# A change to a kernel

A Trainium2 kernel in raw Bass. Each change is traced through the code before it is run; then its result is given, and at the end why.

## The inputs

From the reference program:

~~~python
D_MODEL = 2048
BATCH = 1
SEQ = 256
DEPTH = 1
MEM_LEN = 256
NORM_EPS = 1e-6
DA_HEADS = 8
DA_QK_DIM = 64
DA_V_DIM = 2 * DA_QK_DIM
DA_WIDTH = DA_HEADS * DA_V_DIM
Q_BLOCK = 128
HG_HEADS = 8
HG_DK = 128
HG_DV = 128
HG_WIDTH = HG_HEADS * HG_DV
HG_CHUNK = 64
MIX_WIDTH = DA_WIDTH + HG_WIDTH
DA_Q_COLS = DA_HEADS * 2 * DA_QK_DIM
DA_K_COLS = DA_HEADS * 2 * DA_QK_DIM
DA_V_COLS = DA_WIDTH
HG_KEY_COLS = HG_HEADS * HG_DK
HG_VAL_COLS = HG_HEADS * HG_DV
IN_SIZES = (DA_Q_COLS, DA_K_COLS, DA_V_COLS, HG_KEY_COLS, HG_KEY_COLS, HG_VAL_COLS, HG_VAL_COLS)
IN_COLS = sum(IN_SIZES)
IN_SPLITS = tuple(int(v) for v in np.cumsum(IN_SIZES)[:-1])
REL_BUCKETS = 32
REL_MAX_DIST = 128
CX_HEADS = 4
CX_HEAD_DIM = 128
CX_WIDTH = CX_HEADS * CX_HEAD_DIM
FFN_HIDDEN = ((8 * D_MODEL // 3 + 255) // 256) * 256
N_MIXERS = 2
N_HEADS = 16
HEAD_DIM = 128
N_KV_GROUPS = 4
HEADS_PER_GROUP = N_HEADS // N_KV_GROUPS
CMP_BLOCK = 32
CMP_STRIDE = 16
CMP_HIDDEN = 2 * HEAD_DIM
def setup_inputs(seed=0):
    out = dict(first_inputs(seed))
    for name, value in second_inputs(seed + 1).items():
        if name != "x":
            out[name + "_2"] = value
    return out
def setup_inputs(seed=0):
    import zlib
    import numpy as np
    out = dict(_drawn_inputs(seed))
    spreads = {}
    factors = {'mix_post_g': 3.448,
     'cross_pre_g': 4.381,
     'cross_post_g': 4.263,
     'mem_norm_g': 2.83,
     'ffn_pre_g': 3.685,
     'ffn_post_g': 5.279,
     'da_subln_g': 4.14,
     'hg_onorm_g': 5.927,
     'rel_bias_2': 3.511,
     'mix_norm_g_2': 8.0,
     'ffn_norm_g_2': 6.915,
     'final_norm_g_2': 7.747,
     'cmp_pos_k_2': 8.0,
     'cmp_pos_v_2': 10.162}
    for name, (base, spread) in spreads.items():
        noise = np.random.default_rng([zlib.crc32(name.encode()), seed]).standard_normal(out[name].shape)
        drawn = base * np.exp(spread * noise) if base else spread * noise
        out[name] = __import__('jax').numpy.asarray(drawn.astype(out[name].dtype))
    for name, factor in factors.items():
        out[name] = (out[name] * factor).astype(out[name].dtype)
    return out
~~~

## The kernel

This version passes the check below. Parts that the changes do not touch are left out, as marked.

~~~python
from contextlib import ExitStack
import concourse.bass as bass
from concourse import mybir
F32 = mybir.dt.float32
F32R = mybir.dt.float32r
ALU = mybir.AluOpType
ACT = mybir.ActivationFunctionType
X = mybir.AxisListType.X
P = 128
D = 2048
T = 2
S = T * P
NB = 512
HB = 256
SLOTS = 4
UE = 1024
# ... lines 17 to 19 left out
Q_DA, K_DA, V_DA, F_HG, Q_HG, I_HG, G_HG = (1024 * n for n in range(7))
# ... lines 21 to 25 left out
CX_W = 512
# ... lines 27 to 64 left out
def build(nc, a, out):
    ctx = ExitStack()
    with ctx:
# ... lines 68 to 80 left out
        y_a = at("y_a", [P, 8, T, HB], o_al)
        junk_a = at("junk_a", [P, 2, T, NB], o_ah)
# ... lines 83 to 91 left out
        junk_r = at("junk_r", [P, 2, T, NB], o_r)
        junk_x = at("junk_x", [P, T, D], o_r + 16384)
        y_r = at("y_r", [P, 8, T, HB], o_r + 57344)
# ... lines 95 to 119 left out
        qx = at("qx", [P, T, CX_W], o); o += 4096
# ... lines 121 to 131 left out
        p2 = at("p2", [P, T, IN2], o_r)
# ... lines 133 to 207 left out
        gemms = {
            "in1f": spec(a["w_in"], 8, 2), "in1g": spec(a["w_in"], 8, 2), "in1q": spec(a["w_in"], 8, 4), "in1b": spec(a["w_in"], 8, 6),
            "ckv": spec(a["w_ckv"], 8, 2), "out1h": spec(a["w_out"], 4, 4), "out1": spec(a["w_out"], 4, 4),
            "cq": spec(a["w_cq"], 8, 1), "co": spec(a["w_co"], 2, 4),
            "ff1": spec(a["w_ffn_in"], 8, 22), "fo1": spec(a["w_ffn_out"], 22, 4),
            "in2c": spec(a["nsa_w_in_2"], 8, 2), "in2k": spec(a["nsa_w_in_2"], 8, 4), "cmp": {"units": 20, "chunks": 0},
            "in2q": spec(a["nsa_w_in_2"], 8, 1), "in2r": spec(a["nsa_w_in_2"], 8, 3),
            "out2": spec(a["nsa_w_out_2"], 8, 4),
            "ff2": spec(a["ffn_w_in_2"], 8, 22), "fo2": spec(a["ffn_w_out_2"], 22, 4),
        }
        at_unit, at_pair = 0, [0, 0]
        for name, s in gemms.items():
            s["u0"], s["pair0"] = at_unit, list(at_pair)
# ... lines 221 to 223 left out
            elif name in ("out1h", "in2r"):
# ... lines 225 to 242 left out
        def act_unit(act, cyc, j, n=UE):
            act.wait_ge(raw_full[j % SLOTS], (cyc + j // SLOTS) * 16 + 16)
            act.wait_ge(unit_used, (cyc + j // SLOTS) * SLOTS + j % SLOTS + 1)
            nc.scalar.activation(wh[:, j % SLOTS, 0:n], raw[:, j % SLOTS, 0:n], ACT.Copy).then_inc(hi_done, 1)
        def dve_unit(dve, cyc, j, n=UE):
            dve.wait_ge(hi_done, (cyc + j // SLOTS) * SLOTS + j % SLOTS + 1)
            nc.vector.tensor_tensor(wl[:, j % SLOTS, 0:n], raw[:, j % SLOTS, 0:n],
                                    wh[:, j % SLOTS, 0:n].bitcast(F32), ALU.subtract).then_inc(lo_done, 1)
# ... lines 251 to 262 left out
            ins.then_inc(unit_used, 1)
        def used(s, chunk):
            return SLOTS + s["u0"] + s["units"] * (chunk + 1)
        def cyc_of(s, i):
            return s["u0"] // SLOTS + i * (2 * s["units"] // SLOTS)
        def sp_gemm(sp, name, col=lambda c: c * NB):
            s = gemms[name]
            def body(i, chunks, first):
                for j in range(chunks * s["units"]):
# ... lines 272 to 278 stand in the diff
                for j in range(chunks * s["units"]):
                    if not (first and j < done):
                        act_unit(act, cyc_of(s, i), j)
                    if first and turn:
                        act_lead_in(act, turn, j)
                    if first and held and j == late:
                        held()
                    if first and j in also:
                        also[j]()
                    if j == late and not first:
                        evac(i, -1)
                    if j == s["units"] + late:
                        evac(i, 0)
                if first and turn:
# ... lines 293 to 298 stand in the diff
        def ahead(unit, eng, name, n=AHEAD):
            for j in range(n):
                unit(eng, gemms[name]["u0"] // SLOTS, j)
        def act_copy_out(act, name, dst, norm=None):
            s = gemms[name]
            def evac(i, c):
                chunk = 2 * i + c
                act.wait_ge(unit_used, used(s, chunk))
                if norm is None:
                    nc.scalar.activation(dst(chunk), g[:, 2 * (c % 2):2 * (c % 2) + 2, :], ACT.Copy)\
                      .then_inc(pair_free[c % 2], 1)
                    return
                act.wait_ge(rstd_done, NORM[norm] + 1)
                for t in range(T):
                    ins = nc.scalar.activation(dst(chunk)[:, t, :], g[:, 2 * (c % 2) + t, :], ACT.Copy,
                                               scale=rstd(norm)[:, t:t + 1])
                ins.then_inc(pair_free[c % 2], 1)
            return evac
        def act_squares_out(act, name, post, junk):
            s = gemms[name]
            def evac(i, c):
                chunk = 2 * i + c
                act.wait_ge(unit_used, used(s, chunk))
                for t in range(T):
                    nc.scalar.activation(junk[:, c % 2, t, :], g[:, 2 * (c % 2) + t, :], ACT.Square,
                                         accum_out=ss8[:, t, bass.ds(chunk, 1)]).then_inc(ss_done, 1)
            return evac
        def act_squares_x(act, name, junk):
            s = gemms[name]
            def evac(i, c):
                chunk = 2 * i + c
                act.wait_ge(pair_free[c % 2], s["pair0"][c % 2] + i + (2 if c >= 0 else 1))
                for t in range(T):
# ... lines 332 to 338 stand in the diff
                if first and turn:
                    dve_add_block(dve, turn, 0)
                for j in range(chunks * s["units"]):
                    if not (first and j < done):
                        dve_unit(dve, cyc_of(s, i), j)
                    if first and turn:
                        dve_lead_in(dve, turn, j)
                    if first and j in also:
                        also[j]()
                    if evac and j == late and not first:
                        evac(i, -1)
                    if evac and j == s["units"] + late:
                        evac(i, 0)
# ... lines 352 to 357 stand in the diff
            s = gemms[name]
            def evac(i, c, last=False):
                chunk = 2 * i + c
                dve.wait_ge(ss_done, SS[post] + T * chunk + T)
                if last:
                    link_d(dve, nc.vector.tensor_reduce(ss_y, ss8, X, ALU.add))
                    nc.vector.tensor_scalar(ss_y, ss_y, 1.0 / D, EPS, ALU.mult, ALU.add).then_inc(var_done, 1)
                dve.wait_ge(gb_in, 16 * gains)
                nc.vector.tensor_tensor(y[:, bass.ds(2 * chunk, 2), :, :],
                                        g[:, 2 * (c % 2):2 * (c % 2) + 2, :].rearrange("p t (b n) -> p b t n", b=2),
                                        g_b[:, bass.ds(chunk * NB, NB)].rearrange("p (b o n) -> p b o n", b=2, o=1)
                                        .broadcast_to([P, 2, T, HB]), ALU.mult).then_inc(pair_free[c % 2], 1)
                if last:
                    dve_rstd(dve, post)
                    dve.wait_ge(pair_free[0], s["pair0"][0] + s["chunks"] // 2 + 1)
                    dve.wait_ge(pair_free[1], s["pair0"][1] + s["chunks"] // 2 + 1)
            return evac
        def half_of_mixer(chunk):
            return p1[:, :, bass.ds(chunk * NB + Q_HG, NB)]
        def act_squares_y(act, name, y, junk):
            s = gemms[name]
            def evac(i, c):
                chunk = 2 * i + c
                act.wait_ge(pair_free[c % 2], s["pair0"][c % 2] + i + (2 if c >= 0 else 1))
                for t in range(T):
                    nc.scalar.activation(junk[:, c % 2, t, :].rearrange("p (b n) -> p b n", b=2),
                                         y[:, bass.ds(2 * chunk, 2), t, :], ACT.Square,
                                         accum_out=ss8[:, t, bass.ds(chunk, 1)]).then_inc(ss_done, 1)
            return evac
        def dve_halves_out(dve, name, post, y, gains):
            s = gemms[name]
            def evac(i, c, last=False):
                chunk = 2 * i + c
                yc = y[:, bass.ds(2 * chunk, 2), :, :]
                dve.wait_ge(unit_used, used(s, chunk))
                nc.vector.tensor_tensor(yc, g[:, 2 * (c % 2):2 * (c % 2) + 2, :].rearrange("p t (b n) -> p b t n", b=2),
                                        half_of_mixer(chunk).rearrange("p t (b n) -> p b t n", b=2), ALU.add)\
                  .then_inc(pair_free[c % 2], 1)
                dve.wait_ge(ss_done, SS[post] + T * chunk + T)
                if last:
                    link_d(dve, nc.vector.tensor_reduce(ss_y, ss8, X, ALU.add))
                    nc.vector.tensor_scalar(ss_y, ss_y, 1.0 / D, EPS, ALU.mult, ALU.add).then_inc(var_done, 1)
                dve.wait_ge(gb_in, 16 * gains)
                nc.vector.tensor_tensor(yc, yc, g_b[:, bass.ds(chunk * NB, NB)].rearrange("p (b o n) -> p b o n", b=2, o=1)
                                        .broadcast_to([P, 2, T, HB]), ALU.mult).then_inc(y_scaled, 1)
                if last:
                    dve_rstd(dve, post)
                    dve.wait_ge(y_scaled, 4)
            return evac
        def dve_add_out(dve, name):
            s = gemms[name]
            def evac(i, c, last=False):
                chunk = 2 * i + c
                dve.wait_ge(unit_used, used(s, chunk))
                xc = x[:, :, bass.ds(chunk * NB, NB)]
                nc.vector.tensor_tensor(xc, g[:, 2 * (c % 2):2 * (c % 2) + 2, :], xc, ALU.add).then_inc(pair_free[c % 2], 1)
            return evac
        def pe_gemm(pe, name, hi=None, lo=None, turn=None, also={}):
            s = gemms[name]
            hi, lo = (act_hi, act_lo) if hi is None else (hi, lo)
            def body(i, chunks, first):
                for j in range(chunks * s["units"]):
# ... lines 420 to 424 left out
                    if first and j in also:
                        also[j]()
                    pe_unit(pe, cyc_of(s, i), j, c, hi, lo, 2 * u, u == 0, u == s["units"] - 1)
# ... lines 428 to 431 left out
        for n, parts in (("n1", 2), ("nmem", 2), ("post1", 8), ("ncx", 2), ("postcx", 8), ("nff", 2), ("postff", 8),
                         ("n2", 2), ("nff2", 2), ("nfin", 8)):
# ... lines 434 to 437 left out
        for n, banks in (("n1", 8), ("nmem", 8), ("mixh", 4), ("mix1", 4), ("ncx", 8), ("cx", 2), ("nff", 8), ("ff1", 2 * PAIRS),
                         ("n2", 8), ("mix2", 8), ("nff2", 8), ("ff2", 2 * PAIRS)):
# ... lines 440 to 442 left out
        GAIN = {"n1": 0, "nmem": 1, "ncx": 2, "nff": 3, "n2": 4, "nff2": 5}
        ADDED = {"ncx": ("post1", 0, y_r), "nff": ("postcx", 16, y_r), "n2": ("postff", 32, y_a)}
# ... lines 445 to 449 left out
        def act_sqrt(act, name, sums=ss):
            act.wait_ge(var_done, NORM[name] + 1)
            nc.scalar.activation(rstd(name), sums, ACT.Sqrt).then_inc(sqrt_done, 1)
# ... lines 453 to 474 left out
        def act_lead_in(act, name, j):
# ... lines 476 to 478 left out
            if name in GAIN:
# ... lines 480 to 483 left out
                if j == n + 2:
                    act_sqrt(act, name)
        def act_lead_in_rest(act, name, units):
            if name in GAIN and units < TURNS[name][0] + 3:
                act_sqrt(act, name)
# ... lines 489 to 542 left out
        def after_out2(pe, b):
            c, s = b // 2, gemms["out2"]
            pe.wait_ge(pair_free[c % 2], s["pair0"][c % 2] + c // 2 + 2)
        TURNS = {
            "n1": (8, x_rows, lambda pe, b: pe.wait_ge(x_in[b // 2], 16)),
            "nmem": (8, lambda k, t: memx[:, t, k * P:(k + 1) * P], lambda pe, b: pe.wait_ge(mem_in, 16)),
            "mixh": (8, lambda k, t: mixed_rows(k, t), lambda pe, b: pe.wait_ge(mix_done, 2)),
            "mix1": (4, lambda k, t: mixed_rows(k, t), lambda pe, b: pe.wait_ge(mix_done, 4)),
            "ncx": (8, x_rows, after_add("ncx")),
            "cx": (2, lambda k, t: qx[:, t, k * P:(k + 1) * P], lambda pe, b: [pe.wait_ge(cx_kept[l], CX_H // 2 + 1) for l in LANES]),
            "nff": (8, x_rows, after_add("nff")),
            "n2": (8, x_rows, after_add("n2")),
            "mix2": (8, lambda k, t: p2[:, t, k * P:(k + 1) * P],
                     lambda pe, b: [pe.wait_ge(n_kept[l], N_H // 2 + 1) for l in LANES]),
            "nff2": (8, x_rows, after_out2),
# ... lines 558 to 569 left out
        def sp_gemm_cols(sp, name):
            s = gemms[name]
            def body(i, chunks, first):
                for j in range(16):
                    u = j % 8
                    sp_unit(sp, cyc_of(s, i), j, s["w"][:, 2 * u:2 * u + 2, bass.ds(i * NB + (j // 8) * FH, NB)])
            bodies(sp, s, body)
        def pe_ff_turn(pe, name, i):
            b0 = BANKS[name]
            pe.wait_ge(pair_free[1], gemms[name]["pair0"][1] + i + 2)
# ... lines 580 to 600 left out
        def pe_ffn_in(pe, name, turn):
            s = gemms[name]
            def body(i, chunks, first):
                for j in range(16):
                    c, u = j // 8, j % 8
                    if u == 0:
                        pe.wait_ge(pair_free[c], s["pair0"][c] + i + 1)
                    if first:
                        pe_lead_in(pe, turn, j)
                    if j == 8 and not first:
                        pe_ff_turn(pe, name, i - 1)
# ... lines 612 to 622 stand in the diff
                        if not first:
                            act_ff_turn(act, name, i - 1)
                            act.wait_ge(pair_free[1], s["pair0"][1] + i + 1)
                        act.wait_ge(unit_used, s["u0"] + SLOTS + 16 * i + 8)
                        act.wait_ge(rstd_done, NORM[turn] + 1)
                        for t in range(T):
# ... lines 629 to 636 stand in the diff
                dve.wait_ge(unit_used, s["u0"] + SLOTS + 16 * i + 16)
                for t in range(T):
                    ins = nc.vector.scalar_tensor_tensor(out=ff_h[:, t, :], in0=g[:, 2 + t, :], scalar=rstd(turn)[:, t:t + 1],
                                                         in1=ff_s[:, t, :], op0=ALU.mult, op1=ALU.mult)
                ins.then_inc(pair_free[1], 1)
            def body(i, chunks, first):
# ... lines 643 to 649 stand in the diff
                        mul(i - 1)
# ... lines 651 to 656 stand in the diff
        hg_staged, hg_turned, hg_copied, hg_diffed = sem("hg_staged"), sem("hg_turned"), sem("hg_copied"), sem("hg_diffed")
        hg_decayed, hg_weighted, hg_scored, hg_masked = sem("hg_decayed"), sem("hg_weighted"), sem("hg_scored"), sem("hg_masked")
        hg_summed, hg_far, hg_out, hg_kept = sem("hg_summed"), sem("hg_far"), sem("hg_out"), sem("hg_kept")
        f_all, g_all = p1[:, :, F_HG:F_HG + 1024], p1[:, :, G_HG:G_HG + 1024]
        def act_gates(act):
            def on_f(t, func, out=kk, src=None, done=False, **kw):
                def step():
                    ins = nc.scalar.activation(out[:, t, :], kk[:, t, :] if src is None else src[:, t, :], func, **kw)
                    ins.then_inc(hg_gates, 1) if done else link_a(act, ins)
                return step
            def first_abs():
                act.wait_ge(pair_free[1], gemms["in1f"]["pair0"][1] + 2)
# ... lines 669 to 675 left out
            def after_bulk(t):
                def step():
                    act.wait_ge(hg_bulk, t + 1)
                    on_f(t, ACT.Exp, src=f_all, done=True)()
                return step
            def silu(t):
                def step():
                    act.wait_ge(pair_free[1], gemms["in1g"]["pair0"][1] + 2)
                    nc.scalar.activation(g_all[:, t, :], g_all[:, t, :], ACT.Silu).then_inc(hg_gates, 1)
                return step
# ... lines 686 to 692 stand in the diff
                def step():
                    dve.wait_ge(hg_gates, t + 1)
                    nc.vector.scalar_tensor_tensor(out=f_all[:, t, :], in0=f_all[:, t, :], scalar=0.0, in1=kk[:, t, :],
                                                   op0=ALU.min, op1=ALU.subtract).then_inc(hg_bulk, 1)
                return step
            def one_less_f(t):
                def step():
                    dve.wait_ge(hg_gates, 3 + t)
                    nc.vector.tensor_scalar(kk[:, t, :], kk[:, t, :], -1.0, 1.0, ALU.mult, ALU.add).then_inc(hg_bulk, 1)
                return step
            def gain(t):
                def step():
                    dve.wait_ge(hg_gates, 5 + t)
                    dve.wait_ge(consts_in, CONSTS)
                    link_d(dve, nc.vector.tensor_tensor(
                        p1[:, t, G_HG:G_HG + 1024].rearrange("p (h d) -> p h d", d=HG_D),
                        p1[:, t, G_HG:G_HG + 1024].rearrange("p (h d) -> p h d", d=HG_D),
                        on_g[:, :].rearrange("p (o d) -> p o d", o=1).broadcast_to([P, HG_H, HG_D]), ALU.mult))
# ... lines 711 to 717 stand in the diff
            with pool.Fori(0, HG_H) as h:
                pool.wait_ge(hg_turned, h + 1)
                for dst, src, col in ((lf_s, p1, F_HG), (q_s, p1, Q_HG), (k_s, kk, 0)):
                    nc.gpsimd.tensor_copy(dst[:, :, :], src[:, :, bass.ds(h * HG_D + col, HG_D)]).then_inc(hg_staged, 1)
        def hg_heads(eng, head, turn):
            with eng.Fori(0, 3) as i:
                for c in range(2):
                    head(gemms["in1b"], 2 * i + c, i, c)
            for b in range(8):
                turn(eng, "nmem", b)
            for c in range(2):
                head(gemms["ckv"], 6 + c, 0, c)
        def pe_hg(pe):
# ... lines 731 to 733 left out
            def head(s, h, i, c):
                def units(first, n):
                    if first == 0:
                        pe.wait_ge(pair_free[c], s["pair0"][c] + i + 1)
                    for u in range(first, first + n):
                        pe_unit(pe, cyc_of(s, i), 8 * c + u, c, act_hi, act_lo, 2 * u, u == 0, u == 7)
# ... lines 740 to 776 left out
        def act_hg(act):
            act.sem_inc(hg_kept, 1)
            def head(s, h, i, c):
                def units(first, n):
                    for u in range(first, first + n):
                        act_unit(act, cyc_of(s, i), 8 * c + u)
# ... lines 783 to 794 left out
                mem = s is gemms["ckv"]
                dst = p1[:, :, bass.ds((2 * i + c) * NB + (KV if mem else 0), NB)]
                act_copy_out(act, "ckv" if mem else "in1b", lambda chunk: dst, "nmem" if mem else "n1")(i, c)
# ... lines 798 to 802 left out
        def dve_hg(dve):
# ... lines 804 to 809 left out
            def head(s, h, i, c):
                def units(first, n):
                    for u in range(first, first + n):
                        dve_unit(dve, cyc_of(s, i), 8 * c + u)
# ... lines 814 to 866 left out
        def dve_lambda(dve):
            dve.wait_ge(consts_in, CONSTS)
            for n in range(2):
                link_d(dve, nc.vector.tensor_tensor(lam4[:, 2 * n, :], lam4[:, 2 * n, :], lam4[:, 2 * n + 1, :], ALU.mult))
                link_d(dve, nc.vector.tensor_reduce(st[:, 70 + n:71 + n], lam4[:, 2 * n, :], X, ALU.add))
            nc.vector.tensor_scalar(sub_g[:, :], sub_g[:, :], 1.0 - LAM_INIT, None, ALU.mult).then_inc(lam_step, 1)
            dve.wait_ge(lam_step, 2)
            link_d(dve, nc.vector.tensor_tensor(neg_lam, st[:, 71:72], st[:, 70:71], ALU.subtract))
            link_d(dve, nc.vector.tensor_scalar(neg_lam, neg_lam, -LAM_INIT, None, ALU.add))
        def act_lambda(act):
            act.wait_ge(lam_step, 1)
            nc.scalar.activation(st[:, 70:72], st[:, 70:72], ACT.Exp).then_inc(lam_step, 1)
        def pool_da(pool):
            pool.wait_ge(hg_kept, HG_H + 1)
            pool.wait_ge(pair_free[1], gemms["in1b"]["pair0"][1] + 4)
# ... lines 882 to 887 left out
        oh = gemms["out1h"]
        def sp_half(sp):
            with sp.Fori(0, DA_H // 2) as i:
                for u in range(4):
                    sp_unit(sp, oh["u0"] // SLOTS + i, u, oh["w"][:, 8 + 2 * u:10 + 2 * u, bass.ds(i * NB, NB)])
        def pe_da(pe):
# ... lines 894 to 896 left out
            with pe.Fori(0, DA_H // 2) as i:
# ... lines 898 to 906 left out
                pe_unit(pe, oh["u0"] // SLOTS + i, 0, 0, act_hi, act_lo, 8, True, False)
# ... lines 908 to 916 left out
                for u in range(1, 4):
                    pe_unit(pe, oh["u0"] // SLOTS + i, u, 0, act_hi, act_lo, 8 + 2 * u, False, u == 3)
# ... lines 919 to 930 left out
        def act_da(act):
            for l in LANES:
                act.sem_inc(da_kept[l], 1)
            with act.Fori(0, DA_H // 2) as i:
# ... lines 935 to 943 left out
                for u in range(4, 7):
                    act_unit(act, oh["u0"] // SLOTS + i, u)
# ... lines 946 to 951 left out
                act_unit(act, oh["u0"] // SLOTS + i, 7)
# ... lines 953 to 957 left out
        def dve_da(dve):
# ... lines 959 to 964 left out
            with dve.Fori(0, DA_H // 2) as i:
# ... lines 966 to 992 left out
                for u in range(4, 8):
                    dve_unit(dve, oh["u0"] // SLOTS + i, u)
# ... lines 995 to 1006 left out
        def dve_mix_norm(dve, n):
# ... lines 1008 to 1016 left out
            for t in range(T):
                rows = p1[:, t, src:src + 1024].rearrange("p (h d) -> p h d", d=P)
                scale = s3[:, t, :].rearrange("p (h o) -> p h o", o=1).broadcast_to([P, 8, P])
                gain = (p1[:, t, G_HG:G_HG + 1024].rearrange("p (h d) -> p h d", d=P) if n else
                        sub_g[:, :].rearrange("p (o d) -> p o d", o=1).broadcast_to([P, 8, P]))
                link_d(dve, nc.vector.tensor_tensor(rows, rows, scale, ALU.mult))
                nc.vector.tensor_tensor(rows, rows, gain, ALU.mult).then_inc(mix_done, 1)
# ... lines 1024 to 1031 left out
        def pool_cx(pool):
            pool.wait_ge(pair_free[0], gemms["cq"]["pair0"][0] + 2)
            pool.wait_ge(pair_free[1], gemms["ckv"]["pair0"][1] + 2)
            with pool.Fori(0, CX_H // 2) as i:
                for l in LANES:
                    pool.wait_ge(cx_turned[l], i + 1)
                    nc.gpsimd.tensor_copy(cx_q[l][:, :, :], qx[:, :, bass.ds((2 * i + l) * P, P)]).then_inc(cx_staged[l], 1)
                    nc.gpsimd.tensor_copy(cx_k[l][:, :, :], p1[:, :, bass.ds((2 * i + l) * P + KV, P)])\
                      .then_inc(cx_staged[l], 1)
        def pe_cx(pe):
            pe.wait_ge(pair_free[0], gemms["cq"]["pair0"][0] + 2)
# ... lines 1043 to 1077 left out
        def act_cx(act):
            for l in LANES:
                act.sem_inc(cx_kept[l], 1)
            with act.Fori(0, CX_H // 2) as i:
# ... lines 1082 to 1094 left out
                for l in LANES:
                    act.wait_ge(cx_out[l], i + 1)
                    nc.scalar.activation(qx[:, :, bass.ds((2 * i + l) * P, P)],
# ... lines 1098 to 1116 left out
        cp = gemms["cmp"]
# ... lines 1118 to 1120 left out
        def sp_cmp(sp):
            cyc = cp["u0"] // SLOTS
            wg = gemms["in2k"]["w"]
# ... lines 1124 to 1130 left out
        def pe_blocks(pe):
# ... lines 1132 to 1136 left out
            def turn(b):
                def step():
                    pe.wait_ge(pair_free[b], gemms["in2c"]["pair0"][b] + 2)
                    if b == 1:
                        pe.wait_ge(kc_copied, 1)
                    for n in range(N_G):
                        for t in range(T):
                            ins = nc.tensor.transpose(
                                m[:, BLK_BANKS[b][n // 2], (n % 2) * S + t * P:(n % 2) * S + (t + 1) * P],
                                p2[:, t, KC + b * 512 + n * P:KC + b * 512 + (n + 1) * P], ident[:, :])
# ... lines 1147 to 1182 left out
        def pe_cmp(pe):
            pe.wait_ge(pair_free[0], cp["pair0"][0] + 1)
            for j in range(4):
                pe.wait_ge(lo_done, SLOTS + cp["u0"] + j + 1)
# ... lines 1187 to 1197 left out
            for b in range(2):
                pe.wait_ge(blk_split, 2 * b + 2)
                for j in range(8):
                    u = 4 + 8 * b + j
                    pe.wait_ge(lo_done, SLOTS + cp["u0"] + u + 1)
# ... lines 1203 to 1211 left out
        def act_cmp(act, held):
            for j in range(20):
                act_unit(act, cp["u0"] // SLOTS, j, 192 if j < 4 else UE)
                if j == 3:
                    held()
                if j == 7:
                    act.wait_ge(unit_used, SLOTS + cp["u0"] + 4)
                    for t in range(T):
                        ins = nc.scalar.activation(gate[:, t, :], g[:, t, 0:48], ACT.Sigmoid, scale=rstd("n2")[:, t:t + 1])
                    ins.then_inc(pair_free[0], 1)
        def dve_cmp(dve):
            for j in range(20):
                dve_unit(dve, cp["u0"] // SLOTS, j, 192 if j < 4 else UE)
# ... lines 1225 to 1244 left out
        def act_hidden(act):
            def square():
                act.wait_ge(unit_used, SLOTS + cp["u0"] + 20)
                nc.scalar.activation(gt, hidden, ACT.Square).then_inc(gelu_act, 1)
            def tanh():
                act.wait_ge(gelu_step, 2)
                nc.scalar.activation(gt, gt, ACT.Tanh, scale=0.7978845608028654).then_inc(gelu_act, 1)
            def copy():
                act.wait_ge(g_turned, 1)
                nc.scalar.activation(ght[:, :, :, :], m[:, 3, 0:4 * GB].rearrange("p (b k n) -> p b k n", b=2, k=2), ACT.Copy)\
                  .then_inc(g_copied, 1)
            return {3: square, 4: tanh, 6: copy}
# ... lines 1257 to 1280 left out
        nr = gemms["in2r"]
# ... lines 1282 to 1285 left out
        def n_unit(fn, eng, gi, hj, streams, first, n=1, **kw):
            if streams:
                for u in range(4 * hj + first, 4 * hj + first + n):
                    fn(eng, nr["u0"] // SLOTS + 2 * gi, u, **kw)
        def n_split(fn, eng, gi, hj, streams, first, n=1):
            if streams:
                for u in range(4 * hj + first + AHEAD, 4 * hj + first + AHEAD + n):
                    fn(eng, nr["u0"] // SLOTS + 2 * gi, u)
        def sp_queries(sp):
            with sp.Fori(0, N_G - 1) as gi:
                for u in range(8):
                    sp_unit(sp, nr["u0"] // SLOTS + 2 * gi, u, nr["w"][:, 2 * u:2 * u + 2, bass.ds(gi * NB + NB, NB)])
        def pool_n(pool):
            pool.wait_ge(pair_free[1], nr["pair0"][1] + 1)
            pool.wait_ge(cmp_out, 1)
            with pool.Fori(0, N_G) as gi:
                pool.wait_ge(ng_turned, gi + 1)
                nc.gpsimd.tensor_copy(ns_ks[:, :, :], p2[:, :, bass.ds(gi * P + KS, P)]).then_inc(ng_staged, 1)
                pool.wait_ge(pair_free[0], nr["pair0"][0] + gi + 1)
                nc.gpsimd.tensor_copy(ns_kw[:, :, :], p2[:, :, bass.ds(gi * P + KW, P)]).then_inc(ng_staged, 1)
                with pool.Fori(0, HPG // 2) as hj:
                    i = gi * 2 + hj
                    for l in LANES:
                        pool.wait_ge(n_turned[l], i + 1)
                        nc.gpsimd.tensor_copy(n_q[l][:, :, :], p2[:, :, bass.ds((2 * i + l) * P, P)]).then_inc(n_staged[l], 1)
        def pe_n(pe):
# ... lines 1312 to 1318 left out
            def group(gi, streams):
# ... lines 1320 to 1329 left out
                for hj in range(HPG // 2):
# ... lines 1331 to 1356 left out
                    for l in LANES:
                        bk, w = n_banks[l], n_w[l]
                        pe.wait_ge(n_pt[l], 3 * i + 3)
                        vs = [p2[:, t, bass.ds(gi * P + VS, P)] for t in range(T)]
                        vw = [p2[:, t, bass.ds(gi * P + VW, P)] for t in range(T)]
# ... lines 1362 to 1369 left out
        def act_n(act):
            for l in LANES:
                act.sem_inc(n_kept[l], 1)
            def group(gi, streams):
                for hj in range(HPG // 2):
# ... lines 1375 to 1382 left out
                    n_split(act_unit, act, gi, hj, streams, 0)
# ... lines 1384 to 1389 left out
                    n_split(act_unit, act, gi, hj, streams, 1, 3)
# ... lines 1391 to 1396 left out
                    if hj == 1 and streams:
                        act.wait_ge(unit_used, used(nr, gi))
                        for t in range(T):
                            ins = nc.scalar.activation(p2[:, t, bass.ds(gi * NB + NB, NB)], g[:, t, :], ACT.Copy,
                                                       scale=rstd("n2")[:, t:t + 1])
                        ins.then_inc(pair_free[0], 1)
                    for l in LANES:
                        act.wait_ge(n_out[l], i + 1)
                        nc.scalar.activation(p2[:, :, bass.ds((2 * i + l) * P, P)],
# ... lines 1406 to 1408 left out
        def dve_n(dve):
# ... lines 1410 to 1415 left out
            def group(gi, streams):
                for hj in range(HPG // 2):
                    i = gi * 2 + hj
                    n_split(dve_unit, dve, gi, hj, streams, 0)
# ... lines 1420 to 1450 left out
                    n_split(dve_unit, dve, gi, hj, streams, 1, 3)
# ... lines 1452 to 1457 left out
        def _(sp):
# ... lines 1459 to 1472 left out
            sp_gemm(sp, "in1b")
            sp_gemm(sp, "ckv")
            sp_half(sp)
            sp_gemm(sp, "out1")
            sp_gemm(sp, "cq")
            sp_gemm(sp, "co")
            sp_gemm_cols(sp, "ff1")
            sp_gemm(sp, "fo1")
            sp_gemm(sp, "in2c", lambda c: c * NB + KC)
            sp_gemm(sp, "in2k", lambda c: c * NB + KS)
            sp_cmp(sp)
            sp_gemm(sp, "in2q")
            sp_queries(sp)
            sp_gemm(sp, "out2")
            sp_gemm_cols(sp, "ff2")
            sp_gemm(sp, "fo2")
# ... lines 1489 to 1493 left out
        def _(pool):
# ... lines 1495 to 1508 left out
            pool.wait_ge(lo_evac, BANKS["nmem"] + 8)
# ... lines 1510 to 1515 left out
            pool.wait_ge(pair_free[1], gemms["co"]["pair0"][1] + 3)
            pool.dma_start(g_b[:, :], bcast(a["ffn_post_g"], D)).then_inc(gb_in, 16)
            pool.wait_ge(lo_evac, BANKS["n2"] + 8)
# ... lines 1519 to 1522 left out
            pool.wait_ge(unit_used, SLOTS + cp["u0"] + 12)
            pool.dma_start(b_n[:, :, :], dram_bias[DA_H:DA_H + N_H].rearrange("h p k -> p h k")).then_inc(bias_in, 16)
            pool_n(pool)
            pool.wait_ge(lo_evac, BANKS["ff2"] + 2 * PAIRS)
            pool.dma_start(g_a[:, :], bcast(a["final_norm_g_2"], D)).then_inc(ga_in, 16)
        @block.tensor
        def _(pe):
# ... lines 1530 to 1553 left out
            pe_gemm(pe, "out1", turn="mix1")
            pe_gemm(pe, "cq", turn="ncx")
            pe_cx(pe)
            pe_gemm(pe, "co", turn="cx")
            pe_ffn_in(pe, "ff1", "nff")
            turned_in(pe, "ff1", 2 * PAIRS)
            pe_gemm(pe, "fo1", ht_hi, ht_lo)
            pe_gemm(pe, "in2c", turn="n2")
            pe_gemm(pe, "in2k", also=pe_blocks(pe))
            pe_cmp(pe)
            pe_gemm(pe, "in2q", also=pe_hidden(pe))
            pe_n(pe)
            pe_gemm(pe, "out2", turn="mix2")
            pe_ffn_in(pe, "ff2", "nff2")
            turned_in(pe, "ff2", 2 * PAIRS)
            pe_gemm(pe, "fo2", ht_hi, ht_lo)
        def cols(dst):
            return lambda c: dst[:, :, bass.ds(c * NB, NB)]
        @block.scalar
        def _(act):
            act.sem_inc(pair_free[0], 1)
            act.sem_inc(pair_free[1], 1)
            act.wait_ge(bt_ready, 2)
            nc.scalar.activation(bt[:, :], g[0:24, 0, :], ACT.Copy).then_inc(bt_sb, 1)
            for n in range(4):
                act.wait_ge(x_in[n], 16)
            with_g, with_q = act_gates(act)
            f_out = act_copy_out(act, "in1f", lambda c: p1[:, :, bass.ds(c * NB + F_HG, NB)], "n1")
            g_out = act_copy_out(act, "in1g", lambda c: p1[:, :, bass.ds(c * NB + G_HG, NB)], "n1")
# ... lines 1583 to 1620 stand in the diff
            dve.sem_inc(lo_done, SLOTS)
            nc.vector.memset(tab[32:33, :], MASKED).then_inc(tab_ready, 1)
            dve.wait_ge(bt_ready, 2)
            nc.vector.tensor_copy(bc[:, :, :, :].rearrange("p t c h -> p (t c h)"), g[:, 1, 0:T * NC_ * N_H]).then_inc(bc_sb, 1)
            dve.wait_ge(gains_turned, 1)
            nc.vector.tensor_copy(g_cols[:, :], g[:, 2, 0:6 * 16]).then_inc(gains_ready, 1)
            dve.wait_ge(gains_ready, 1)
            with_g, with_q = dve_gates(dve)
# ... lines 1629 to 1635 stand in the diff
            for b in range(4, 8):
# ... lines 1637 to 1658 stand in the diff
            dve_rstd(dve, "nfin")
            dve.wait_ge(ga_in, 16)
            for t in range(T):
                nc.vector.scalar_tensor_tensor(out=x[:, t, :], in0=x[:, t, :], scalar=rstd("nfin")[:, t:t + 1],
                                               in1=g_a[:, :], op0=ALU.mult, op1=ALU.mult).then_inc(fin_done, 1)
_INS = ["x", "mem", "w_in", "w_out", "w_cq", "w_ckv", "w_co", "w_ffn_in", "w_ffn_out", "mix_pre_g", "mix_post_g",
        "cross_pre_g", "cross_post_g", "mem_norm_g", "ffn_pre_g", "ffn_post_g", "da_subln_g", "hg_onorm_g",
        "lambda_q1", "lambda_k1", "lambda_q2", "lambda_k2", "rel_bias", "rel_bias_2", "mix_norm_g_2", "ffn_norm_g_2",
        "final_norm_g_2", "nsa_w_in_2", "nsa_w_out_2", "cmp_pos_k_2", "cmp_w1_k_2", "cmp_w2_k_2", "cmp_pos_v_2",
# ... lines 1668 to 1689 left out
~~~

## The check

Each version is built for the chip and then run in the instruction-level simulator with its race detector on. The run must end, and the outputs must be finite and agree with the reference within bounds. A version can fail by a data race, a semaphore race, a deadlock, NaN or inf, wrong values, a read of memory that it has not written, or a refusal by the build. The simulator fills memory that was never written with NaN and refuses most reads of bytes that still belong to an earlier tile.

## Change 1, to the kernel above

~~~diff
--- before.py
+++ after.py
@@ -272,7 +272,7 @@
                     c, u = 2 * i + j // s["units"], j % s["units"]
                     sp_unit(sp, cyc_of(s, i), j, s["w"][:, 2 * u:2 * u + 2, bass.ds(col(c), NB)])
             bodies(sp, s, body)
-        def act_gemm(act, name, evac, turn=None, held=None, hold=False, also={}, done=0):
+        def act_gemm(act, name, evac, turn=None, held=None, hold=False, also={}, done=0, then=None):
             s = gemms[name]
             late = min(3, s["units"] - 1)
             def body(i, chunks, first):
@@ -293,6 +293,8 @@
                     act_lead_in_rest(act, turn, chunks * s["units"])
             bodies(act, s, body)
             n = s["chunks"]
+            if then:
+                ahead(act_unit, act, then)
             if not hold:
                 evac(*((n // 2, -1) if n > 1 else (0, 0)))
         AHEAD = 3
@@ -332,7 +334,7 @@
                     nc.scalar.activation(junk[:, c % 2, t, :], x[:, t, bass.ds(chunk * NB, NB)], ACT.Square,
                                          accum_out=ss8[:, t, bass.ds(chunk, 1)]).then_inc(ss_done, 1)
             return evac
-        def dve_gemm(dve, name, evac=None, turn=None, also={}, done=0):
+        def dve_gemm(dve, name, evac=None, turn=None, also={}, done=0, then=None):
             s = gemms[name]
             late = min(3, s["units"] - 1)
             def body(i, chunks, first):
@@ -352,6 +354,8 @@
                 if first and turn:
                     dve_lead_in_rest(dve, turn, chunks * s["units"])
             bodies(dve, s, body)
+            if then:
+                ahead(dve_unit, dve, then)
             if evac:
                 evac(s["chunks"] // 2, -1, True)
         def dve_scale_out(dve, name, post, y, gains):
@@ -612,11 +616,12 @@
                     pe_unit(pe, cyc_of(s, i), j, c, act_hi, act_lo, 2 * u, u == 0, u == 7)
             bodies(pe, s, body)
             pe_ff_turn(pe, name, PAIRS - 1)
-        def act_ffn_in(act, name, turn):
+        def act_ffn_in(act, name, turn, then):
             s = gemms[name]
             def body(i, chunks, first):
                 for j in range(16):
-                    act_unit(act, cyc_of(s, i), j)
+                    if not first or j >= AHEAD:
+                        act_unit(act, cyc_of(s, i), j)
                     if first:
                         act_lead_in(act, turn, j)
                     if j == 11:
@@ -629,8 +634,9 @@
                             ins = nc.scalar.activation(ff_s[:, t, :], g[:, t, :], ACT.Silu, scale=rstd(turn)[:, t:t + 1])
                         ins.then_inc(pair_free[0], 1)
             bodies(act, s, body)
+            ahead(act_unit, act, then)
             act_ff_turn(act, name, PAIRS - 1)
-        def dve_ffn_in(dve, name, turn):
+        def dve_ffn_in(dve, name, turn, then):
             s = gemms[name]
             def mul(i):
                 dve.wait_ge(pair_free[0], s["pair0"][0] + i + 2)
@@ -643,7 +649,8 @@
                 if first:
                     dve_add_block(dve, turn, 0)
                 for j in range(16):
-                    dve_unit(dve, cyc_of(s, i), j)
+                    if not first or j >= AHEAD:
+                        dve_unit(dve, cyc_of(s, i), j)
                     if first:
                         dve_lead_in(dve, turn, j)
                     if j == 3 and not first:
@@ -651,6 +658,7 @@
                     if j == 11 and not first:
                         dve_ff_turn(dve, name, i - 1)
             bodies(dve, s, body)
+            ahead(dve_unit, dve, then)
             mul(PAIRS - 1)
             dve_ff_turn(dve, name, PAIRS - 1)
         hg_gates, hg_bulk = sem("hg_gates"), sem("hg_bulk")
@@ -686,7 +694,8 @@
             with_g = {4: first_abs, 5: on_f(1, ACT.Abs, src=f_all), 6: on_f(0, ACT.Exp, scale=-1.0),
                       7: on_f(1, ACT.Exp, scale=-1.0), 8: on_f(0, ACT.Ln, bias=1.0, done=True),
                       9: on_f(1, ACT.Ln, bias=1.0, done=True), 12: mem_squares_first, 13: mem_squares(1, junk_m1)}
-            with_q = {1: lambda: act_sqrt(act, "nmem"), 4: after_bulk(0), 5: after_bulk(1), 6: silu(0), 7: silu(1)}
+            with_q = {1: lambda: act_sqrt(act, "nmem"), 4: after_bulk(0), 5: after_bulk(1), 6: silu(0), 7: silu(1),
+                      10: lambda: act_lambda(act)}
             return with_g, with_q
         def dve_gates(dve):
             def log_f(t):
@@ -711,7 +720,7 @@
                 return step
             with_g = {10: log_f(0), 11: log_f(1)}
             with_q = {0: lambda: dve_var(dve, "nmem"), 2: lambda: dve_rstd(dve, "nmem"), 5: one_less_f(0),
-                      6: one_less_f(1), 7: gain(0), 8: gain(1)}
+                      6: one_less_f(1), 7: gain(0), 8: gain(1), 9: lambda: dve_lambda(dve)}
             return with_g, with_q
         def pool_hg(pool):
             pool.wait_ge(hg_bulk, 4)
@@ -1583,38 +1592,36 @@
             act_gemm(act, "in1f", f_out, "n1", hold=True)
             act_gemm(act, "in1g", g_out, held=lambda: f_out(1, -1), hold=True, also=with_g)
             act_gemm(act, "in1q", act_copy_out(act, "in1q", lambda c: p1[:, :, bass.ds(c * NB + Q_HG, NB)], "n1"),
-                     held=lambda: g_out(1, -1), also=with_q)
-            act_lambda(act)
+                     held=lambda: g_out(1, -1), also=with_q, then="in1b")
             act.wait_ge(bt_stored, 16)
-            ahead(act_unit, act, "in1b", SLOTS)
+            act_unit(act, gemms["in1b"]["u0"] // SLOTS, AHEAD)
             act_hg(act)
             act_mix_norm(act, 1)
             for b in range(4, 8):
                 act_turn_bank(act, "mixh", b)
             act_da(act)
             act_mix_norm(act, 0)
-            act_gemm(act, "out1", act_squares_y(act, "out1", y_r, junk_r), "mix1", done=SLOTS)
+            act_gemm(act, "out1", act_squares_y(act, "out1", y_r, junk_r), "mix1", done=SLOTS, then="cq")
             act_sqrt(act, "post1", ss_y)
-            act_gemm(act, "cq", act_copy_out(act, "cq", cols(qx), "ncx"), "ncx")
-            ahead(act_unit, act, "co", SLOTS)
+            act_gemm(act, "cq", act_copy_out(act, "cq", cols(qx), "ncx"), "ncx", done=AHEAD, then="co")
+            act_unit(act, gemms["co"]["u0"] // SLOTS, AHEAD)
             act_cx(act)
-            act_gemm(act, "co", act_squares_out(act, "co", "postcx", junk_r), "cx", done=SLOTS)
+            act_gemm(act, "co", act_squares_out(act, "co", "postcx", junk_r), "cx", done=SLOTS, then="ff1")
             act_sqrt(act, "postcx", ss_y)
-            act_ffn_in(act, "ff1", "nff")
-            act_gemm(act, "fo1", act_squares_out(act, "fo1", "postff", junk_a))
+            act_ffn_in(act, "ff1", "nff", "fo1")
+            act_gemm(act, "fo1", act_squares_out(act, "fo1", "postff", junk_a), done=AHEAD, then="in2c")
             act_sqrt(act, "postff", ss_y)
             c_out = act_copy_out(act, "in2c", lambda c: p2[:, :, bass.ds(c * NB + KC, NB)], "n2")
             k_out = act_copy_out(act, "in2k", lambda c: p2[:, :, bass.ds(c * NB + KS, NB)], "n2")
-            act_gemm(act, "in2c", c_out, "n2", hold=True)
+            act_gemm(act, "in2c", c_out, "n2", hold=True, done=AHEAD)
             act_gemm(act, "in2k", k_out, held=lambda: c_out(1, -1), hold=True, also=act_blocks(act))
             act_cmp(act, lambda: k_out(2, -1))
-            act_gemm(act, "in2q", act_copy_out(act, "in2q", cols(p2), "n2"), also=act_hidden(act))
+            act_gemm(act, "in2q", act_copy_out(act, "in2q", cols(p2), "n2"), also=act_hidden(act), then="in2r")
             act_compressed(act)
-            ahead(act_unit, act, "in2r")
             act_n(act)
-            act_gemm(act, "out2", lambda i, c: None, "mix2", done=AHEAD)
-            act_ffn_in(act, "ff2", "nff2")
-            act_gemm(act, "fo2", act_squares_x(act, "fo2", junk_a))
+            act_gemm(act, "out2", lambda i, c: None, "mix2", done=AHEAD, then="ff2")
+            act_ffn_in(act, "ff2", "nff2", "fo2")
+            act_gemm(act, "fo2", act_squares_x(act, "fo2", junk_a), done=AHEAD)
             act_sqrt(act, "nfin", ss_y)
         @block.vector
         def _(dve):
@@ -1629,7 +1636,6 @@
             dve_gemm(dve, "in1f", turn="n1")
             dve_gemm(dve, "in1g", also=with_g)
             dve_gemm(dve, "in1q", also=with_q)
-            dve_lambda(dve)
             ahead(dve_unit, dve, "in1b", SLOTS)
             dve_hg(dve)
             dve_mix_norm(dve, 1)
@@ -1637,22 +1643,23 @@
                 dve_turn_bank(dve, "mixh", b)
             dve_da(dve)
             dve_mix_norm(dve, 0)
-            dve_gemm(dve, "out1", dve_halves_out(dve, "out1", "post1", y_r, 1), "mix1", done=SLOTS)
-            dve_gemm(dve, "cq", turn="ncx")
+            dve_gemm(dve, "out1", dve_halves_out(dve, "out1", "post1", y_r, 1), "mix1", done=SLOTS,
+                     then="cq")
+            dve_gemm(dve, "cq", turn="ncx", done=AHEAD)
             ahead(dve_unit, dve, "co", SLOTS)
             dve_cx(dve)
-            dve_gemm(dve, "co", dve_scale_out(dve, "co", "postcx", y_r, 2), "cx", done=SLOTS)
-            dve_ffn_in(dve, "ff1", "nff")
-            dve_gemm(dve, "fo1", dve_scale_out(dve, "fo1", "postff", y_a, 3))
-            dve_gemm(dve, "in2c", turn="n2")
+            dve_gemm(dve, "co", dve_scale_out(dve, "co", "postcx", y_r, 2), "cx", done=SLOTS, then="ff1")
+            dve_ffn_in(dve, "ff1", "nff", "fo1")
+            dve_gemm(dve, "fo1", dve_scale_out(dve, "fo1", "postff", y_a, 3), done=AHEAD, then="in2c")
+            dve_gemm(dve, "in2c", turn="n2", done=AHEAD)
             dve_gemm(dve, "in2k", also=dve_blocks(dve))
             dve_cmp(dve)
             dve_gemm(dve, "in2q", also=dve_hidden(dve))
             ahead(dve_unit, dve, "in2r")
             dve_n(dve)
-            dve_gemm(dve, "out2", dve_add_out(dve, "out2"), "mix2", done=AHEAD)
-            dve_ffn_in(dve, "ff2", "nff2")
-            dve_gemm(dve, "fo2", dve_add_out(dve, "fo2"))
+            dve_gemm(dve, "out2", dve_add_out(dve, "out2"), "mix2", done=AHEAD, then="ff2")
+            dve_ffn_in(dve, "ff2", "nff2", "fo2")
+            dve_gemm(dve, "fo2", dve_add_out(dve, "fo2"), done=AHEAD)
             dve.wait_ge(ss_done, SS["nfin"] + 8)
             link_d(dve, nc.vector.tensor_reduce(ss_y, ss8, X, ALU.add))
             nc.vector.tensor_scalar(ss_y, ss_y, 1.0 / D, EPS, ALU.mult, ALU.add).then_inc(var_done, 1)
~~~

### Trace

1. The hunks in order:
- `act_gemm` and `dve_gemm` gain `then`, which converts three units of the next product (`wh`/`wl` slots 0–2, `hi_done`/`lo_done`) ahead of the last `evac`.
- `act_ffn_in` and `dve_ffn_in` skip units 0–2 of the first body and run `ahead(then)` after the bodies.
- `with_q` takes `act_lambda` at 10 on ACT and `dve_lambda` at 9 on DVE (`st[:,70:72]`, `lam4`, `sub_g`, `lam_step`).
- ACT and DVE programs: `done=`/`then=` pairs are added, and the old lambda calls and some `ahead` calls go.

2. Is every unit still converted exactly once and in order? `hi_done` and `lo_done` are counts, so a skip or repeat would shift everything after it.

| Product | ACT | DVE |
|---|---|---|
| in1b | `then` 0–2, then `act_unit(..., AHEAD)` = 3 | `ahead` 4 |
| cq | `then` from out1, `done=AHEAD` | same |
| co | `then` 0–2, single unit 3, `done=SLOTS` | `ahead` 4, `done=SLOTS` |
| ff1 | `then` from co, first body skips j<3 | same |
| fo1 | `then` from ff1, `done=AHEAD` | same |
| in2c | `then` from fo1, `done=AHEAD` | same |
| in2r | `then` from in2q | `ahead` unchanged |
| ff2 | `then` from out2, skipped | same |
| fo2 | `then` from ff2, `done=AHEAD` | same |

For out2, `n_split` at gi=2, hj=1 gives units 8–10 past the group base 16, that is 24–26 of a 24-unit product: out2's 0–2, matching its `done=AHEAD`. No unit is lost or doubled.

3. Do the slot numbers agree? `ahead` uses `u0 // SLOTS`, which needs u0 to be a multiple of 4. Taking units × chunks, u0 runs in1f 0, in1g 16, in1q 32, in1b 64, ckv 112, out1h 128, out1 144, cq 160, co 168, ff1 176 (22 chunks of 8 = 176), fo1 352, in2c 440, in2k 456, cmp 488, in2q 508, in2r 516, out2 540, ff2 572, fo2 748. All divide by 4, so slots and `raw_full` counts follow on.

4. Can an early conversion overwrite a live slot? For global unit U, `act.wait_ge(unit_used, (cyc + j // SLOTS) * SLOTS + j % SLOTS + 1)` asks for U+1. With the initial SLOTS that `used` includes, that means unit U-4 has been consumed. For cq, u0=160: unit 162 waits for 163, so unit 158 is consumed; out1's last unit 159 sits in slot 3 and is not touched. DVE waits for `hi_done` of the same unit, so its `wl` write follows the same consumption. `raw` is gated by `raw_full`. The SP program's order is unchanged; the body of `sp_unit` is left out.

5. Can `then` before the last evacuation deadlock? The ahead units need PE through the product's last unit but one. PE starts chunk n-1 when `pair_free[1]` has the increment for chunk n-3.
- out1: 4 units, late=3, 8 units a body. Chunk 1 is evacuated at j=3 of body 1, chunk 2 at j=7, so chunk 3 can run before the final `evac(2,-1)`.
- co: 2 units, late=1. Chunk 0 goes at j=3 of the first body, chunk 1 at j=1 of the second, chunk 2 at j=3. Unit 178 needs co's unit 174 (chunk 3's first), which needs chunk 1's increment. It comes earlier on DVE, and its `ss_done` comes earlier on ACT.
- fo1: late=3, evacuation at j=25.
- cq, one chunk: `evac(0,0)` follows. Unit 170 needs cq's unit 166, which needs no evacuation of cq itself.

DVE's ahead waits `hi_done`, which ACT raises before its own last evacuation. Then DVE's last evacuation meets `ss_done`, and ACT meets `var_done`. In out1 ACT's squares wait on DVE's add, which sits after conversions ACT has already fed. No cycle forms.

6. The FFN tail: ff1 has PAIRS = 11 pairs (22 chunks). In pair 10, PE at j=8 runs `pe_ff_turn(9)`, needing `mul(9)`, which DVE does at j=3. ACT's units 12–15 follow its j=11 block. Then fo1's units 0–2 (352–354) wait for units up to 350, pair 10's j=14. PE's units 9–15 wait only on conversions printed before. `mul(10)` needs the ACT silu of j=11 and unit 15, converted before `ahead`. Then `pe_ff_turn(10)` and both final turns follow. For i=0, `act_lead_in` and `dve_lead_in` still run at j=0–2; only the conversion is skipped. This closes with the order body, `ahead`, `mul`.

7. ff2 after out2: does moving DVE's last `dve_add_out` behind three conversions block PE? Unit 574 needs out2's unit 570, inside chunk 3. PE's turn of x needs chunk 3's increment (`after_out2`), but the conversions do not need that turn. The add then runs and the turn proceeds.

8. Lambda: ACT j=10 waits `lam_step` 1, from DVE j=9. DVE unit 9 needs ACT's unit 9, earlier in ACT order. DVE then waits `lam_step` 2 at ACT j=10, whose unit 10 needs PE's unit 6. DVE has already converted units 0–9. `held` at j=3 has released chunk 1 of in1g, and chunk 0 was released at j=11 of in1g. `gain(1)` at j=8 meets `silu(1)` at ACT j=7. No circle is in the printed lines; PE's in1q call is left out.

9. Are lambda's operands ready earlier? `dve_lambda` opens with `dve.wait_ge(consts_in, CONSTS)`, as `gain` already did, so `lam4` and `sub_g` are loaded. The Trainium skill's VectorE page says a same-engine read-after-write is not made safe by the drain: the two multiplies and reductions use `link_d`, whose definition is left out, and the chain moves whole. The crossing to ACT and back stays on `lam_step`. The steps run only in the unrolled first body, under `if first and j in also`, so no increment repeats.

10. `bt_stored`: in1b's units 0–2 now precede that wait on ACT. They write `wh` slots 0–2, already rewritten many times by in1f, in1g and in1q without that wait, so it cannot be guarding those slots.

11. in2r conversion now precedes in2q's evacuation and `act_compressed`. Previously the evacuation already needed all eight in2q units consumed before `act_compressed`, so PE's unit 6 cannot depend on it. `act_hidden` steps 3, 4 and 6 are in the body, still earlier.

12. `pair_free` increments keep their engines and relative order. The added units touch no PSUM, so no bank pair is new. `AHEAD` and `ahead` are bound before any call, and both `ffn_in` call sites pass the new argument.

13. Weighing: no fault was found. The riskiest access is ACT's early write of `wh` while PE finishes the previous product, closed by the `unit_used` wait of U+1 in `act_unit`. The lambda handshake is next, closed by DVE j=9 preceding ACT j=10. The forecast is that it passes, with a small remainder for the left-out lines.

Verdict before the run: it passes the check (chance of passing: 90 in 100).

### Result

The version passed the check.

## Why change 1 passed

A near version deadlocked:

~~~text
DeadlockException: Deadlock detected!
simulate(): machine quiescent with 49 timeline(s) still parked — deadlock:
  core 0 I-10017: parked on SemWait { wait: SyncWait { sync_type: semaphore, id: 179, ant_name: Some("lam_step"), wait_mode: sem_ge_imm, wait_value: Some(1), wait_reg: None }, receive_overhead_ns: 8 }
  core 0 I-12653: parked on SemWait { wait: SyncWait { sync_type: semaphore, id: 104, ant_name: Some("hi_done"), wait_mode: sem_ge_imm, wait_value: Some(43), wait_reg: None }, receive_overhead_ns: 7 }
[cut]
~~~

From that version to this one:

~~~diff
--- before.py
+++ after.py
@@ -696,5 +696,5 @@
                       9: on_f(1, ACT.Ln, bias=1.0, done=True), 12: mem_squares_first, 13: mem_squares(1, junk_m1)}
             with_q = {1: lambda: act_sqrt(act, "nmem"), 4: after_bulk(0), 5: after_bulk(1), 6: silu(0), 7: silu(1),
-                      9: lambda: act_lambda(act)}
+                      10: lambda: act_lambda(act)}
             return with_g, with_q
         def dve_gates(dve):
@@ -721,5 +721,5 @@
             with_g = {10: log_f(0), 11: log_f(1)}
             with_q = {0: lambda: dve_var(dve, "nmem"), 2: lambda: dve_rstd(dve, "nmem"), 5: one_less_f(0),
-                      6: one_less_f(1), 7: gain(0), 8: gain(1), 10: lambda: dve_lambda(dve)}
+                      6: one_less_f(1), 7: gain(0), 8: gain(1), 9: lambda: dve_lambda(dve)}
             return with_g, with_q
         def pool_hg(pool):
~~~

The easiest place to break is the lambda handshake, now inside the in1q loops. DVE raises `lam_step` to 1 and later waits for 2. ACT waits for 1, then raises it to 2. Each engine also runs conversions in program order, and DVE's unit j waits for ACT's `hi_done` of the same unit.

In the near version `act_lambda` stood at 9 and `dve_lambda` at 10. in1q has u0 = 32, so DVE's unit 10 waits for `hi_done` 32 + 10 + 1 = 43, the value in the message. ACT converts unit 10 only after its step at 9, which is parked on `lam_step` 1. That is the message's other wait. Each waits for the other. The message names no engines, so reading I-10017 as ACT and I-12653 as DVE is likely, from the code.

Here `9: lambda: dve_lambda(dve)` needs only `hi_done` 42, given by ACT's unit 9, which comes before any lambda wait. `10: lambda: act_lambda(act)` then finds 1 and raises 2. ACT's unit 10 itself waits for `unit_used` 43, meaning in1q's unit 6 is consumed, and DVE split that unit earlier. The rule comes from the code: the producer's step may not need a conversion that the waiter issues after its wait.

The trace in hindsight. The forecast was right. Step 8 decided it: DVE's lambda step at j=9 needs only ACT's unit 9, which ACT converts before its `lam_step` wait, and that is what the near version's order broke. The recount agrees with the products' u0 values, out2's units 24–26 in step 2, unit 158 behind 162 in step 4, 174 behind 178 in step 5, 350 behind 354 in step 6 and 570 behind 574 in step 7. Step 8 left PE's in1q call open, step 4 the body of `sp_unit`, and step 9 `link_d`; step 5 also relies on `bodies`, which is not printed. The pass settles in the simulator that none of these deadlocks or races in this version; a run on the chip is not run.

To carry over. When a two-way semaphore handshake is moved into per-unit loops of two engines, check that the first producer's step index needs no unit that the waiter converts only after its wait, counting the conversion that precedes the step in the same trip.
